# Transformer layer with forgetting and sparse attention and gated feed-forward network

A Trainium2 kernel in Tile, and a series of changes to it. Each change is traced through the code, then its result is given.

The first loop loads sixteen slices of the input and of the first weights, splits each into a high and a low float32r part on ScalarE and VectorE, and accumulates products in four PSUM tiles. Projection units then run as generators of 32 steps each, and `weave` interleaves their matmuls with window compression, gates and the attention steps of `attend`. The output projection follows, and then the feed-forward blocks, which are built from factored block products whose parts are kept in SBUF and partly in DRAM. Tiles share slots by tag: a tile takes a slot at its first write and waits until the earlier tile in that slot has had all its accesses. Data dependencies order the engines, and `keep_in_program_order` fixes chosen instructions further.

## The inputs

The reference program's inputs, by name, type and shape:

~~~text
x: float32 [1, 512, 2048]
attn_norm: float32 [1, 2048]
w_in: float32 [1, 2048, 5664]
fox_forget_bias: float32 [1, 8]
fox_q_norm: float32 [1, 128]
fox_k_norm: float32 [1, 128]
nsa_q_norm: float32 [1, 128]
cmp_k_norm: float32 [1, 128]
slc_k_norm: float32 [1, 128]
win_k_norm: float32 [1, 128]
cmp_pos_k: float32 [1, 32, 128]
cmp_pos_v: float32 [1, 32, 128]
cmp_w_k: float32 [1, 32, 128, 128]
cmp_w_v: float32 [1, 32, 128, 128]
w_out: float32 [1, 2048, 2048]
ffn_norm: float32 [1, 2048]
w_gate: float32 [1, 2048, 5632]
w_up: float32 [1, 2048, 5632]
w_down: float32 [1, 5632, 2048]
~~~

## The kernel

This version passes the check below. Parts that the changes do not touch are left out, as marked.

~~~python
from contextlib import ExitStack
import concourse.bass as bass
import concourse.tile as tile
from concourse import mybir
from concourse._compat import with_exitstack
from concourse.masks import make_identity
F32 = mybir.dt.float32
FR = mybir.dt.float32r
AF = mybir.ActivationFunctionType
OP = mybir.AluOpType
AX = mybir.AxisListType
PSUM = bass.MemoryType.PSUM
PACE = mybir.DependencyInfo(mybir.DependencyClass.Sync, mybir.DependencyReason.DATA)
P = 128
D = 2048
T = 512
NK = D // P
HD = 128
NH = 8
NB = T // P
DFF = 5632
NF = DFF // P
NJ = NF // 2
NG = 4
HALF = 8
SCALE = HD ** -0.5
EPS = 1e-6
BIG = 1e30
FAR = 1e33
V_FQ, V_FK, V_NQ, V_CK, V_SK, V_WK = range(6)
V_AN = 6
V_FN = V_AN + NK
V_PK = V_FN + NK
V_PV = V_PK + 32
V_N = V_PV + 32
POFF = (0, 128, 384, 768)
TOFF = (0, 512, 1024, 896)
PROD = ((1, 2, 0, 0), (6, 1, 1, 0), (0, 0, 2, 0), (5, 5, 0, 1), (3, 4, 1, 1), (4, 3, 2, 1), (2, 6, 3, 0))
FORM = 2 * 7 * 256
OFF_BIG = (0,) * 16
OFF_FORM = 48
SHIFT = 8
SKEW = 48
UW = 4 * T + 64
KT = T + 32
FIN = 7
WSLOT = 2 * HALF * P + P
DOWN1 = ((2, 2, 0, 0), (0, 0, 0, 1), (1, 3, 1, 0), (3, 1, 1, 1))
DOWN2 = ((2, 2, 1, 0), (0, 1, 0, 0), (1, 0, 0, 1))
UNITS = 2 * NJ
NOX = 8
WARM = 8
@with_exitstack
def hybrid_layer(ctx: ExitStack, tc: tile.TileContext, xT, vec, ffb, wfirst, wgate, win, cmpw, wout, wgu, wdn, out):
    nc = tc.nc
    pinned = [False]
    def pin(ins):
        return tc.keep_in_program_order(ins) if pinned[0] else ins
    def tt(*args, op):
        return pin(nc.vector.tensor_tensor(*args, op=op))
    def act(*args, **kw):
        return pin(nc.scalar.activation(*args, **kw))
    def load(dst, src):
        return pin(nc.sync.dma_start(dst, src))
    pers = ctx.enter_context(tc.tile_pool(name="pers", bufs=1))
    att = ctx.enter_context(ExitStack())
    ctx.enter_context(tc.tile_pool(name="pad", bufs=1, side="right")).tile([P, 112], F32, name="pad")
    wst_ = ctx.enter_context(ExitStack())
    wpl = wst_.enter_context(tc.tile_pool(name="wpl", bufs=1, side="right"))
    oxp = att.enter_context(tc.tile_pool(name="oxp", bufs=1))
    ap_ = att.enter_context(tc.tile_pool(name="att", bufs=1))
    ps = ctx.enter_context(tc.tile_pool(name="ps", bufs=1, space=PSUM))
    nc.scalar.preload_act_table_set("natural_log_exp_and_others")
    vt = pers.tile([P, V_N], F32, name="vt")
    bigm = pers.tile([P, 16 * 2 * T + 128], FR, name="bigm")
    def big(i):
        at = i * 2 * T + OFF_BIG[i]
        return bigm[:, at:at + 2 * T].rearrange("p (s t) -> p s t", s=2)
    dr = ctx.enter_context(tc.tile_pool(name="dr", bufs=1, space=bass.MemoryType.DRAM))
    wsum = [dr.tile([P, 2, T], F32, name=f"wsum{u}") for u in range(UNITS)]
# ... lines 81 to 89 left out
    def sum_weights(after):
        step = next(wsums, None)
        if step is not None:
            d = nc.gpsimd.dma_start(step[0], step[1], **step[2])
            tc.add_manual_dep(d.ins, after.ins.name, PACE)
    def ftile(name):
        return pers.tile([P, T], F32, tag="f", name=name, bufs=4)
    def split(dst, src, scale=None, neg=None):
        if scale is None:
            act(dst[:, 0], src, AF.Copy)
            tt(dst[:, 1], src, dst[:, 0].bitcast(F32), op=OP.subtract)
        else:
            nc.scalar.activation(dst[:, 0], src, AF.Copy, scale=scale)
            nc.vector.scalar_tensor_tensor(dst[:, 1], src, scale, dst[:, 0].bitcast(F32),
                                           op0=OP.mult, op1=OP.subtract)
    def load_w(src, name, skew=0):
        n = src.shape[-1]
        st = wpl.tile([P, HALF * P], F32, tag="ws", name=f"ws_{name}", bufs=3)
        load(st[:, :n], src)
        wp = wpl.tile([P, WSLOT], FR, tag="wp", name=f"wp_{name}", bufs=2)
        wp = wp[:, skew:skew + 2 * HALF * P].rearrange("p (s c) -> p s c", s=2)
        split(wp[:, :, :n], st[:, :n])
        return wp
    def mm3(o, lh, ll, rh, rl, start, stop):
        nc.tensor.matmul(o, lh, rh, start=start, stop=False)
        nc.tensor.matmul(o, lh, rl, start=False, stop=False)
        nc.tensor.matmul(o, ll, rh, start=False, stop=stop)
    def run(steps):
        for _ in steps:
            pass
    def weave(main, sides, at=0):
        done = [0] * len(sides)
        for i, _ in enumerate(main, at + 1):
            for s, (lo, hi, n, gen) in enumerate(sides):
                while done[s] < n and i >= lo + (hi - lo) * done[s] / n:
                    next(gen, None)
                    done[s] += 1
    def gemm_steps(o, srcs, mov, name):
        k = 0
        for j, src in enumerate(srcs):
            wp = load_w(src, f"{name}_{j}")
            for kk in range(src.shape[-1] // P):
                s = slice(kk * P, (kk + 1) * P)
                mm3(o, wp[:, 0, s], wp[:, 1, s], mov[k][:, 0, :], mov[k][:, 1, :],
                    k == 0, k == len(mov) - 1)
                k += 1
                yield
        assert k == len(mov)
    def gemm(*args):
        run(gemm_steps(*args))
    nc.scalar.dma_start(vt, vec)
    def v1(i):
        return vt[:, i:i + 1]
    ident = pers.tile([P, P], F32, name="ident")
    make_identity(nc, ident)
    onesf = ftile("onesf")[:, :P]
    nc.vector.memset(onesf, 1.0)
    ones = pers.tile([P, P], FR, name="ones")
    nc.vector.tensor_copy(ones, onesf)
    def rsqrt(dst, src, n, tmp):
        nc.scalar.activation(dst, src, AF.Ln, scale=1.0 / n, bias=EPS)
        nc.scalar.activation(dst, dst, AF.Exp, scale=-0.5)
        nc.scalar.activation(tmp, dst, AF.Square)
        nc.vector.scalar_tensor_tensor(tmp, src, n * EPS, tmp, op0=OP.add, op1=OP.mult)
        nc.vector.tensor_scalar(tmp, tmp, -0.5 / n, 1.5, op0=OP.mult, op1=OP.add)
        nc.vector.tensor_tensor(dst, dst, tmp, op=OP.mult)
    def colsum(o, src, fr):
        split(fr, src)
        nc.tensor.matmul(o, ones, fr[:, 0], start=True, stop=False)
        nc.tensor.matmul(o, ones, fr[:, 1], start=False, stop=True)
    xg = []
    acc = pers.tile([P, T], F32, name="acc")
    rstd = pers.tile([P, T], F32, name="rstd")
    def row_rstd(name):
        fr = ap_.tile([P, 2, T], FR, tag="fr", name=f"fr_{name}")
        o = ps.tile([P, T], F32, tag="m", name=f"ps_{name}")
        colsum(o, acc, fr)
        rsqrt(rstd, o, float(D), ftile(f"tmp_{name}"))
    dc = ap_.tile([P, NB, 32], F32, name="dc")
    nc.gpsimd.iota(dc, pattern=[[P, NB], [-16, 32]], base=-31, channel_multiplier=1, allow_small_or_imprecise_dtypes=True)
    mc = ap_.tile([P, NB, 32], F32, name="mc")
    nc.vector.tensor_scalar(mc, dc, 0.0, None, op0=OP.is_ge)
    nc.gpsimd.affine_select(dc, dc, pattern=[[P, NB], [-16, 32]], compare_op=OP.is_ge, fill=FAR, base=-31, channel_multiplier=1)
    gneg = ap_.tile([P, 2], F32, name="gneg")
    nc.vector.tensor_scalar_mul(gneg[:, 0:1], v1(V_FQ), -SCALE)
    nc.vector.tensor_scalar_mul(gneg[:, 1:2], v1(V_NQ), -SCALE)
    nproj = [0]
    live = {}
    rT = ap_.tile([P, NB], F32, name="rT")
    e2 = ap_.tile([P, NB], F32, name="e2")
    def token_rstd():
        o = ps.tile([P, T], F32, tag="m", name="ps_rT")
        for i in range(NB):
            nc.tensor.transpose(o[:, i * P:(i + 1) * P], rstd[:, i * P:(i + 1) * P], ident)
        nc.vector.tensor_copy(rT, o[:, ::P])
        nc.vector.tensor_tensor(e2, rT, rT, op=OP.mult)
        nc.vector.reciprocal(e2, e2)
        nc.vector.tensor_scalar_mul(e2, e2, HD * EPS)
    def scaled(z, name):
        t = oxp.tile([P, T], F32, tag="ox", name=f"t_{name}", bufs=NOX)
        nc.vector.tensor_tensor(t, z, rstd, op=OP.mult)
        return t
    def unit(z, name, src, per, width, n, done):
        groups = len(z)
        for j in range(NK // per):
            wp = load_w(src[j], f"{name}_{j}", SKEW)
            for g in range(groups):
                for kk in range(per):
                    k = j * per + kk
                    w = slice(kk * width, kk * width + n)
                    for b in range(NB // groups):
                        c = slice((g * NB // groups + b) * P, (g * NB // groups + b + 1) * P)
                        o = z[g][:, b]
                        nc.tensor.matmul(o, xg[k][:, 0, c], wp[:, 0, w], start=(k == 0 and b == 0), stop=False,
                                         skip_group_check=True)
                        nc.tensor.matmul(o, xg[k][:, 0, c], wp[:, 1, w], start=False, stop=False, skip_group_check=True)
                        nc.tensor.matmul(o, xg[k][:, 1, c], wp[:, 0, w], start=False, stop=(k == NK - 1),
                                         skip_group_check=True)
                    if groups == 2 or kk % 2:
                        yield
                if j == NK // per - 1:
                    done(g)
    def pair_steps(name, done):
        i = nproj[0]
        nproj[0] += 1
        z = [ps.tile([P, 2, 2 * P], F32, tag="g", name=f"ps_{name}{g}", bufs=2) for g in range(2)]
        yield from unit(z, name, win[i], 4, 2 * P, 2 * P, lambda g: done(g, z[g]))
    def spare(name, dtype=F32):
        return oxp.tile([P, 5 * T], dtype, tag="x5", name=name)
    def spare_unit(name):
        return spare(name, FR)
    def unit_tile(name):
        return ap_.tile([P, UW], FR, tag="u", name=name, bufs=4)
    def normed(na, nb, ga, gb, tile=unit_tile):
        t = ap_.tile([P, NB, 2, P], F32, tag="tk", name=f"t_{na}")
        st = ap_.tile([P, 3, NB, 2], F32, tag="sn", name=f"sn_{na}", bufs=2)
        w, y, v = st[:, 0], st[:, 1], st[:, 2]
        def done(g, z):
            c = slice(2 * g, 2 * g + 2)
            nc.scalar.activation(t[:, c].rearrange("p b a d -> p b (a d)"), z, AF.Copy)
            sq = ftile(f"sq_{na}{g}")
            nc.scalar.activation(sq, z.rearrange("p b c -> p (b c)"), AF.Square)
            nc.vector.tensor_reduce(w[:, c], sq.rearrange("p (b a d) -> p b a d", b=2, a=2), axis=AX.X, op=OP.add)
        yield from pair_steps(na, done)
        def finish():
            nc.vector.tensor_tensor(w, w, e2[:, :, None].to_broadcast([P, NB, 2]), op=OP.add)
            nc.scalar.activation(y, w, AF.Ln, scale=1.0 / HD)
            nc.scalar.activation(y, y, AF.Exp, scale=-0.5)
            nc.vector.scalar_tensor_tensor(v, w, -0.5 / HD, y, op0=OP.mult, op1=OP.mult)
            nc.vector.tensor_tensor(v, v, y, op=OP.mult)
            nc.vector.scalar_tensor_tensor(y, v, 1.5, y, op0=OP.add, op1=OP.mult)
            nc.vector.tensor_tensor(t, t, y[:, :, :, None].to_broadcast([P, NB, 2, P]), op=OP.mult)
            yield
            r = tile(na)
            at = [r[:, a * 2 * T:(a + 1) * 2 * T].rearrange("p (s t) -> p s t", s=2) for a in range(2)]
            if na[:2] == "ks":
                kc = r[:, :2 * KT].rearrange("p (s t) -> p s t", s=2)
                live["kc" + na[2:]], live["kt" + na[2:]] = kc, r
                at = [kc[:, :, 32:], r[:, 2 * KT:].rearrange("p (s t) -> p s t", s=2)]
                if na == "ks1":
                    nc.scalar.activation(kc[:, :, :32], Kc[:, :, 32:].bitcast(F32), AF.Copy)
            for a, (name, gain) in enumerate(((na, ga), (nb, gb))):
                o = ps.tile([P, T], F32, tag="t", name=f"nT_{name}", bufs=2)
                for i in range(NB):
                    nc.tensor.transpose(o[:, i * P:(i + 1) * P], t[:, i, a, :], ident)
                d = at[a]
                split(d, o, gain)
                live[name] = d
                yield
        live["finish"] = finish()
    def stream(units):
        behind = iter(())
        for steps in units:
            for i, _ in enumerate(steps):
                if i in (FIN, FIN + 2):
                    next(behind, None)
                yield
            behind = live.pop("finish", iter(()))
            next(behind, None)
        live["finish"] = behind
    def split_values(r, i, z):
        nc.scalar.activation(r[:, 0, i], z, AF.Copy, scale=rT[:, i:i + 1])
        nc.vector.scalar_tensor_tensor(r[:, 1, i], z, rT[:, i:i + 1], r[:, 0, i].bitcast(F32), op0=OP.mult, op1=OP.subtract)
    def value_tile(na, nb):
        r = unit_tile(na)[:, :4 * T].rearrange("p (s b c) -> p s b c", s=2, b=NB)
        live[na], live[nb] = r[:, :, :, :P], r[:, :, :, P:]
        return r
    def values(na, nb):
        r = []
        def done(g, z):
            if not r:
                r.append(value_tile(na, nb))
            for b in range(2):
                split_values(r[0], 2 * g + b, z[:, b])
        yield from pair_steps(na, done)
    def values_and_gates(na, nb):
        z = [ps.tile([P, 1, 2 * P + 32], F32, tag=tag, name=f"ps_fg{i}", bufs=2) for i, tag in enumerate(("g", "g", "s", "s"))]
        r = []
        def done(i):
            if not r:
                r.append(value_tile(na, nb))
            split_values(r[0], i, z[i][:, 0, :2 * P])
            nc.vector.tensor_scalar_mul(tf[:, i], z[i][:, 0, 2 * P:], rT[:, i:i + 1])
        yield from unit(z, "fg", wgate, 2, 3 * P, 2 * P + 32, done)
    def both_keys(kt, x):
        first = x * KT
        second = 2 * KT + x * T - 32
        a = kt[:, first:first + P + 32]
        return bass.AP(tensor=a.tensor, offset=a.offset, ap=[a.ap[0], [second - first, 2], [1, P + 32]])
    class Branch:
        def __init__(self, name, q, k, v, nbs, gcol):
            self.name, self.q, self.k, self.v, self.nbs, self.gcol = name, q, k, v, nbs, gcol
        def scores(self):
            name, q, k = self.name, self.q, self.k
            self.p = p = ap_.tile([P, 1280], F32, tag="p", name=f"p_{name}", bufs=2)
            st = ap_.tile([P, 3, NB], F32, tag="st", name=f"st_{name}", bufs=4)
            for i in reversed(range(NB)):
# ... lines 307 to 309 left out
                if i == 0 and self.kc is not None:
                    if self.start:
                        live["m"] = ps.tile([P, T], F32, tag="m", name=f"m_{name}")
# ... lines 313 to 317 left out
                elif self.kc is not None and self.start and i < NB - 1:
                    s = ps.tile([P, T], F32, tag="s", name=f"s_{name}{i}", bufs=2)
# ... lines 320 to 322 left out
                elif i == 0:
                    s = ps.tile([P, T], F32, tag="s", name=f"s_{name}{i}", bufs=2)
# ... lines 325 to 330 left out
                else:
                    s = ps.tile([P, T], F32, tag="s", name=f"s_{name}{i}", bufs=2)
# ... lines 333 to 346 left out
        def transposes(self):
            name, p = self.name, self.p
            self.pt = pt = ap_.tile([P, 2, 1280], FR, tag="pt", name=f"pt_{name}")
            for js in ((0,), (1, 3), (2,)):
                b = ps.tile([P, T], F32, tag="t", name=f"pT_{name}{js[0]}", bufs=2)
# ... lines 352 to 368 left out
    def keep(h, o):
# ... lines 370 to 376 left out
        elif h < NH - 1:
            oT[h] = ap_.tile([P, 2 * T], F32, tag=("fr", "tk")[h - NH + 3], name=f"o{h}")[:, :T]
        else:
            oT[h] = oxp.tile([P, T], F32, tag="ox", name=f"o{h}", bufs=NOX)
        nc.scalar.activation(oT[h], o, AF.Copy)
    def windows(which, pos):
        for half in range(2):
            if half == 0:
                xb = (ap_.tile([P, 2 * 1280], FR, tag="pt", name=f"xb_{which}") if which == "kc" else spare_unit(f"xb_{which}"))
            else:
                xb = unit_tile(f"xb_{which}")
                nc.vector.tensor_scalar_mul(xb[:, 4 * T:4 * T + 16], ident[:, :16], 0.0)
            live[which, half] = xb
            at = xb[:, :4 * T].rearrange("p (l s g n) -> p s g l n", l=16, s=2, g=2)
            for g in range(2):
                tmp = ftile(f"xt_{which}{half}{g}").rearrange("p (l n) -> p l n", l=16)
                pv = vt[:, pos + 16 * half:pos + 16 * half + 16, None].to_broadcast([P, 16, 32])
                nc.vector.tensor_tensor(tmp, tokens[which][g].rearrange("p (n l) -> p l n", l=16), pv, op=OP.add)
                nc.scalar.activation(at[:, 0, g], tmp, AF.Copy)
                nc.vector.tensor_tensor(at[:, 1, g], tmp, at[:, 0, g].bitcast(F32), op=OP.subtract)
                yield
    def window(which, l):
        at = l % 16 * P + l // 16
        return live[which, l // 16][:, at:at + P]
    def compress(which):
        z = ps.tile([P, 2, P], F32, tag="m", name=f"z_{which}")
        wi = 0 if which == "kc" else 4
        for b in range(8):
            st = oxp.tile([P, T], F32, tag="ox", name=f"ws_{which}{b}", bufs=NOX)
            nc.sync.dma_start(st, cmpw[wi + b // 2, :, b % 2 * T:(b % 2 + 1) * T])
            wp = ap_.tile([P, 2, T], FR, tag="p", name=f"wp_{which}{b}", bufs=2)
            split(wp, st)
            for jj in range(4):
                l = 4 * b + jj
                nc.tensor.matmul(z, window(which, l), wp[:, :, jj * P:(jj + 1) * P], start=(l == 0), stop=(l == 31))
                yield
        keep_z = ap_.tile([P, NB, 32], F32, tag="ct", name=f"zs_{which}", bufs=2)
        r = keep_z[:64].rearrange("p b c -> p (b c)")
        nc.scalar.activation(r, z[64:, 0], AF.Copy)
        nc.vector.tensor_tensor(r, r, z[:64, 0], op=OP.add)
        nc.vector.tensor_tensor(r, r, z[:64, 1], op=OP.add)
        if which == "kc":
            zks = ftile("zks")[:64, :P]
            ss = ap_.tile([64, 4], F32, name="ss")
            nc.scalar.activation(zks, r, AF.Square, accum_out=ss[:, 0:1])
            rsqrt(ss[:, 1:2], ss[:, 0:1], float(HD), ss[:, 2:3])
            nc.vector.tensor_scalar_mul(zks, r, ss[:, 1:2])
            yield
            zkT = ps.tile([P, 64], F32, tag="t", name="zkT", bufs=2)
            nc.tensor.transpose(zkT, zks, ident[:64, :64])
            split(Kc, zkT, v1(V_CK))
            nc.scalar.activation(live["kc0"][:, :, :32], Kc[:, :, :32].bitcast(F32), AF.Copy)
        else:
            yield
            hl = ap_.tile([P, 2, P], FR, tag="p", name="Vhl", bufs=2)[:64]
            nc.scalar.activation(hl[:, 0], r, AF.Copy)
            nc.vector.tensor_tensor(hl[:, 1], r, hl[:, 0].bitcast(F32), op=OP.subtract)
            yield
            for g in range(2):
                c = slice(32 * g, 32 * g + 32)
                for to, part in enumerate((0, 0, 1)):
                    nc.scalar.activation(Vc[32 * to:32 * to + 32, g], hl[c, part].bitcast(F32), AF.Copy)
                    yield
    def compressed(h, q, t):
# ... lines 441 to 448 left out
        st = ap_.tile([P, 3, NB], F32, tag="st", name=f"stc{h}", bufs=4)
# ... lines 450 to 460 left out
        pc = ap_.tile([P, NB, 3, 32], F32, tag="pc", name=f"pc{h}")
        nc.scalar.activation(pc, t[:, :, None, :].to_broadcast([P, NB, 3, 32]), AF.Copy)
        yield
        b = ps.tile([P, T], F32, tag="t", name=f"pcT{h}", bufs=2)
        for i in range(NB):
            nc.tensor.transpose(b[:96, i * P:(i + 1) * P], pc[:, i].rearrange("p r c -> p (r c)"), ident)
        pt = ap_.tile([P, T], FR, tag="fr", name=f"ptc{h}")
# ... lines 468 to 472 left out
    gate = ap_.tile([P, NB, 24], F32, name="gate")
    tf = ap_.tile([P, NB, 32], F32, name="tf")
    ncq = ap_.tile([P, NB, NH], F32, name="ncq")
    Kc = ap_.tile([P, 2, 64], FR, name="Kc")
    Vc = ap_.tile([96, 2, P], FR, name="Vc")
    cumd = dr.tile([NH, T], F32, name="cumd")
    tokens = {}
    def gates():
        bf = ap_.tile([P, NH], F32, name="bf")
        nc.sync.dma_start(bf, bass.AP(tensor=ffb.tensor, offset=ffb.offset, ap=[[0, P], [1, NH]]))
        nc.scalar.activation(gate, tf[:, :, 8:32], AF.Exp, scale=-1.0)
        nc.vector.tensor_scalar_add(gate, gate, 1.0)
        nc.vector.reciprocal(gate, gate)
        lf = ap_.tile([P, 3, NB, NH], F32, name="lf")
        nc.vector.tensor_tensor(lf[:, 0], tf[:, :, 0:8], bf[:, None, :].to_broadcast([P, NB, NH]), op=OP.add)
        nc.vector.scalar_tensor_tensor(lf[:, 1], lf[:, 0], -1.0, lf[:, 0], op0=OP.mult, op1=OP.min)
        nc.scalar.activation(lf[:, 1], lf[:, 1], AF.Exp)
        nc.scalar.activation(lf[:, 1], lf[:, 1], AF.Ln, bias=1.0)
        nc.vector.scalar_tensor_tensor(lf[:, 2], lf[:, 0], 0.0, lf[:, 1], op0=OP.min, op1=OP.subtract)
        lfr = ap_.tile([P, 2, NB, NH], FR, name="lfr")
        split(lfr, lf[:, 2])
        tri = ap_.tile([P, T], FR, tag="fr", name="tri")
        trif = ftile("trif")
        nc.vector.memset(trif, 1.0)
        nc.gpsimd.affine_select(trif, trif, pattern=[[1, T]], compare_op=OP.is_ge, fill=0.0, base=0, channel_multiplier=-1)
        nc.vector.tensor_copy(tri, trif)
        yield
        cu = ps.tile([P, T], F32, tag="m", name="ps_cum")
        for j in range(NB):
            for hl in range(2):
                nc.tensor.matmul(cu[:NH, j * P:], lfr[:, hl, j, :], tri[:, :T - j * P],
                                 start=(j == 0 and hl == 0), stop=(j == NB - 1 and hl == 1))
        yield
        cum = ftile("cum")
        nc.vector.tensor_copy(cum[:NH], cu[:NH])
        nc.sync.dma_start(cumd, cum[:NH])
        yield
        tq = ps.tile([P, NB, NH], F32, tag="t", name="ps_cq", bufs=2)
        for i in range(NB):
            nc.tensor.transpose(tq[:, i, :], cum[:NH, i * P:(i + 1) * P], ident[:NH, :NH])
        nc.vector.tensor_scalar_mul(ncq, tq, -1.0)
    def slopes(h):
        nb = ap_.tile([P, T], F32, tag="nb", name=f"nb{h}", bufs=2)
        nc.gpsimd.iota(nb, pattern=[[-1, T]], base=384, channel_multiplier=1, allow_small_or_imprecise_dtypes=True)
        nc.gpsimd.tensor_scalar(nb, nb, 2.0 ** -(h + 1), 0.0, op0=OP.mult, op1=OP.add)
        nc.gpsimd.affine_select(nb, nb, pattern=[[-1, T]], compare_op=OP.is_ge, fill=FAR, base=384, channel_multiplier=1)
        live[f"nb{h}"] = nb
    def forget_row(h):
        if h < NH:
            live[f"ck{h}"] = ck = ap_.tile([P, T], F32, tag="ck", name=f"ckb{h}")
            nc.sync.dma_start(ck, cumd[h:h + 1, :].to_broadcast([P, T]))
    def branches(first, last):
        for h in range(first, last):
            if h < NH:
                g = h // 4
                q = live.pop(f"qn{h}")
                if h == 0:
                    slopes(0)
                nb = live.pop(f"nb{h}")
                for b, c in (("s", 1), ("w", 2)):
                    br = Branch(f"{b}{h}", q, live[f"k{b}{g}"], f"v{b}{g}", lambda i: nb[:, T - P * (i + 1):], 3 * h + c)
                    br.head, br.start, br.stop, br.kc, br.kt = NH + h, b == "s", b == "w", live[f"kc{g}"], live[f"kt{g}"]
                    if b == "s":
                        br.ct = ap_.tile([P, NB, 32], F32, tag="ct", name=f"ct{h}", bufs=2)
                        live[f"c{h}"] = compressed(h, q, br.ct)
                    br.side = live[f"c{h}"]
                    br.more = (lambda: slopes(h + 1)) if b == "s" and h < NH - 1 else (lambda: None)
                    yield br
            else:
                f = h - NH
                q, k = live.pop(f"qf{f}"), live.pop(f"kf{f}")
                if f == 0:
                    forget_row(0)
                ck = live.pop(f"ck{f}")
                def nbs(i):
                    n = P * (i + 1)
                    nb = ap_.tile([P, T], F32, tag="nb", name=f"nbf{f}{i}", bufs=2)
                    nc.gpsimd.tensor_scalar(nb[:, :n], ck[:, :n], ncq[:, i, f:f + 1], 1.0, op0=OP.add, op1=OP.mult)
                    nc.gpsimd.affine_select(nb[:, n - P:n], nb[:, n - P:n], pattern=[[-1, P]], compare_op=OP.is_ge,
                                            fill=BIG, base=0, channel_multiplier=1)
                    return nb[:, :n]
                br = Branch(f"f{f}", q, k, f"vf{f}", nbs, None)
                br.head, br.start, br.stop, br.side, br.kc = f, True, True, iter(()), None
                br.more = lambda: forget_row(f + 1)
                yield br
    def attend(brs):
        def products(b):
            if b.start:
                live["o"] = ps.tile([P, T], F32, tag="o", name=f"o_{b.name}")
            c = b.pv(live["o"], b.start, b.stop)
            for _ in range(3):
                next(c)
            yield
            run(c)
            if b.start and not b.stop:
                next(b.side)
                return
            keep(b.head, live["o"])
            yield
        last = None
        for b in brs:
            a = b.scores()
            t = last.transposes() if last else iter(())
            for n in range(4):
                next(a)
                next(t, None)
                if n == 0:
                    b.more()
                if n == 3 and not b.start:
                    next(b.side)
                if n != 2 or not b.start:
                    yield
                if n == 3 and b.start and b.head >= NH:
                    next(b.side)
                    yield
            if last:
                yield from products(last)
            last = b
        t = last.transposes()
        next(t)
        next(t)
        yield
        run(t)
        yield
        yield from products(last)
    def chain(*gens):
        for g in gens:
            yield from g
    def nsa_q(h):
        return normed(f"qn{h}", f"qn{h + 1}", gneg[:, 1:2], gneg[:, 1:2], spare_unit if h % 4 == 0 else unit_tile)
    def fox_qk(h):
        return normed(f"qf{h}", f"kf{h}", gneg[:, 0:1], v1(V_FK))
    def fox_v(h):
        return values(f"vf{h}", f"vf{h + 1}")
    def nsa_k(g):
        return normed(f"ks{g}", f"kw{g}", v1(V_SK), v1(V_WK))
    first = [ps.tile([P, T], F32, tag=tag, name=f"ps_first{i}", bufs=2) for i, tag in enumerate("sstt")]
    early = spare("early")
    warm = ps.tile([P, NB, P], F32, tag="g", name="warm", bufs=2)
    for i in range(WARM):
        tc.keep_in_program_order(nc.tensor.matmul(warm, ones, ones[:, None, :].to_broadcast([P, NB, P]), start=True, stop=True))
    def square(k, xs):
        if k == 0:
            tc.keep_in_program_order(nc.scalar.activation(acc, xs, AF.Square))
        else:
            sq = ftile(f"sq{k}")
            nc.scalar.activation(sq, xs, AF.Square)
            nc.vector.tensor_tensor(acc, acc, sq, op=OP.add)
    for k in range(NK):
        xs = oxp.tile([P, T], F32, tag="ox", name=f"x_{k}", bufs=NOX)
        nc.sync.dma_start(xs, xT[k])
        ws = early[:, k % 5 * T:(k % 5 + 1) * T]
        nc.sync.dma_start(ws, wfirst[k])
        t = big(k)
        wp = wpl.tile([P, WSLOT], FR, tag="wp", name=f"w0p_{k}", bufs=2)
        wp = wp[:, :2 * HALF * P].rearrange("p (s c) -> p s c", s=2)
        cs = [slice(j * P, (j + 1) * P) for j in range(4)]
        if k == 0:
            g = v1(V_AN)
            order0 = tc.keep_in_program_order
            order0(nc.scalar.activation(t[:, 0], xs, AF.Copy, scale=g))
            order0(nc.vector.tensor_copy(wp[:, 0, :T], ws))
            order0(nc.vector.tensor_tensor(wp[:, 1, :T], ws, wp[:, 0, :T].bitcast(F32), op=OP.subtract))
            order0(nc.vector.scalar_tensor_tensor(t[:, 1], xs, g, t[:, 0].bitcast(F32), op0=OP.mult, op1=OP.subtract))
            for wl, xl in ((0, 0), (1, 0), (0, 1)):
                for j in range(4):
                    order0(nc.tensor.matmul(first[j], wp[:, wl, cs[j]], t[:, xl], start=not wl + xl, stop=False))
        else:
            split(t, xs, v1(V_AN + k))
            split(wp[:, :, :T], ws)
            for j in range(4):
                mm3(first[j], wp[:, 0, cs[j]], wp[:, 1, cs[j]], t[:, 0], t[:, 1], False, k == NK - 1)
            if k == 1:
                square(0, xg_in)
            square(k, xs)
        xg_in = xs
        xg.append(t)
    k0 = nsa_k(0)
    next(k0)
    row_rstd("r1")
    def unload():
        token_rstd()
        yield
        for j, which in enumerate(("kc", "vc")):
            tokens[which] = []
            for g in range(2):
                tokens[which].append(scaled(first[2 * j + g], f"{which}{g}"))
                yield
    order = list(range(NH, 2 * NH)) + list(range(NH))
    om = []
    def out_split():
        t = big(len(om))
        split(t, oT[order[len(om)]])
        om.append(t)
    def out_splits():
        for _ in range(8):
            out_split()
            yield
    U = 32
    units = [k0, values_and_gates("vs0", "vw0"), nsa_q(0), nsa_q(2), nsa_k(1), nsa_q(4), values("vs1", "vw1"), nsa_q(6),
             fox_qk(0), fox_v(0)]
    for h in range(0, NH - 2, 2):
        units += [fox_qk(h + 1), fox_qk(h + 2), fox_v(h + 2)]
    units.append(fox_qk(NH - 1))
    rest = attend(branches(0, 2 * NH))
    plan = [(2, 30, 9, chain(unload(), windows("kc", V_PK))), (26, 42, 4, windows("vc", V_PV)),
            (34, 62, 36, compress("kc")), (66, 105, 52, chain(gates(), compress("vc")))]
    first_score = 3 * U + FIN + 4
    plan.append((first_score, 10 * U, 8 * 9 + 7 * 2, rest))
    for a, b in ((10.05, 11.25), (11.35, 12.55), (12.6, 14.25), (14.35, 15.55), (15.6, 17.25), (17.35, 18.55), (18.6, 20)):
        plan.append((a * U, b * U, 5, rest))
    plan.append((19 * U + 17, 20 * U, 8, out_splits()))
    weave(stream(units), plan)
    x1steps = {}
    z = [ps.tile([P, T], F32, tag="g", name=f"po{n}", bufs=2) for n in (0, HALF)]
    def first_outs():
        wp = {}
        for m, k0, k1 in ((0, 0, 8), (1, 0, 8), (0, 8, 14), (1, 8, 12), (0, 14, 16), (1, 12, 16)):
            if k0 % HALF == 0:
                n = m * HALF
                wp[m] = load_w(wout[n, k0 // HALF], f"o{n}_{k0 // HALF}")
            for k in range(k0, k1):
                if k == len(om):
                    out_split()
                c = slice(k % HALF * P, (k % HALF + 1) * P)
                mm3(z[m], wp[m][:, 0, c], wp[m][:, 1, c], om[k][:, 0, :], om[k][:, 1, :], k == 0, k == NK - 1)
                yield
    plan = [(7, 10, 2, live.pop("finish")), (9, 27, 12, rest)]
    weave(first_outs(), plan)
    run(rest)
    att.close()
    ffp = ctx.enter_context(tc.tile_pool(name="ffp", bufs=1, reuse_waits="tile"))
    x1d = [dr.tile([P, T], F32, name=f"x1d{n}") for n in range(NK)]
    ad = [dr.tile([P, 7, 256], F32, name=f"ad{j}") for j in range(NJ)]
    forma = ffp.tile([P, 2 * FORM + OFF_FORM], FR, tag="fa", name="forma", bufs=1)
    formx = ffp.tile([P, 2 * FORM], FR, name="formx")
    formy = ffp.tile([P, 2 * FORM], FR, tag="fy", name="formy", bufs=1)
    def cut(m, at, n):
        return m[:, at:at + n]
# ... lines 712 to 715 left out
    def form_sums(raw):
        tt(raw[:, 3:5], raw[:, 7:8].to_broadcast([P, 2, 256]), raw[:, 0:3:2], op=OP.subtract)
        tt(raw[:, 5], raw[:, 4], raw[:, 0], op=OP.subtract)
        tt(raw[:, 6], raw[:, 5], raw[:, 1], op=OP.add)
    def form_parts(pair, raw):
        split(forms[pair].rearrange("p s f t -> p s (f t)"), raw[:, 0:7].rearrange("p f t -> p (f t)"))
    def x1_steps(m):
        pair, second = m // 2, m % 2
        n = pair + HALF * second
        xr = ftile(f"xr{n}")
        load(xr, xT[n])
        t = ftile(f"x1_{n}")
        yield
        tt(t, live["z"], xr, op=OP.add)
        pin(nc.scalar.dma_start(x1d[n], t))
        if not second:
            live["raw"] = ffp.tile([P, 8, 256], F32, tag="r", name=f"raw{pair}", bufs=2)
# ... lines 733 to 748 left out
    for m in range(2, NK):
        n = m // 2 + HALF * (m % 2)
        z = ps.tile([P, T], F32, tag="g", name=f"po{n}", bufs=2)
# ... lines 752 to 770 left out
    fpl = ctx.enter_context(tc.tile_pool(name="fpl", bufs=1, side="right", reuse_waits="tile"))
    cb = fpl.tile([P, 4, T], F32, name="cb")
    fpl.tile([P, WSLOT - 4 * T], F32, name="between")
    ca = fpl.tile([P, 4, T], F32, name="ca")
    cc = fpl.tile([P, 2, T], F32, name="cc")
    cslots = [ca[:, 0:2], ca[:, 2:4], cc]
    asum = cb.rearrange("p a t -> p (a t)").rearrange("p (f t) -> p f t", f=8)
    def ctile():
        cslots.append(cslots.pop(0))
        return cslots[-1]
    raws = {}
    ORDER = list(range(2 * NJ * NG))
    ORDER[-2:] = ORDER[:-3:-1]
    def fetch(i):
# ... lines 785 to 788 left out
        else:
            pool, tag, bufs = (fpl, "r0", 1) if i == 0 or i % 3 == 2 else (ffp, "r", 2)
            r = pool.tile([P, 8, 256], F32, tag=tag, name=f"r{i}", bufs=bufs)
        raws[i] = r
        load(r[:, 0:4].rearrange("p f c -> p (f c)"), wgu[i // NG % 2, i // NG // 2, ORDER[i] % NG])
    def sums(i):
        r = raws[i]
        tt(r[:, 4:6], r[:, 1:3], r[:, 0:1].to_broadcast([P, 2, 256]), op=OP.add)
        tt(r[:, 6], r[:, 4], r[:, 2], op=OP.add)
        tt(r[:, 7], r[:, 6], r[:, 3], op=OP.add)
# ... lines 799 to 809 left out
    def parts(i):
        run(part_steps(i))
    def halves(x):
        return x.rearrange("p (h t) -> p h t", h=2)
    def both(x):
        return x[:, None].to_broadcast([P, 2, 256])
# ... lines 816 to 837 left out
    def gate_out(j, q):
        yield from evict(q, f"g{j}")
        g = live[f"g{j}"]
        tt(g, g, rstd[:, None, :].to_broadcast([P, 2, T]), op=OP.mult)
        yield
        act(g, g, AF.Silu)
        yield
# ... lines 845 to 855 left out
    WAT = [(formx, 80)] + [(bigm, i * 32 * P) for i in range(3)]
    AAT = [(formx, 33 * P), (bigm, 96 * P + OFF_FORM), (bigm, 112 * P + OFF_FORM)]
    RING = [(fpl, "r0", 1), (ffp, "r", 2), (ffp, "r", 2)]
    raww, rawa, ahead = {}, {}, {}
    turn = [0, 0]
    def fetch2(dst, src):
        d = nc.sync.dma_start(dst, src)
        tc.keep_in_program_order(d)
        return d
    def t2(j):
        m, at = (live["fa"], j - 8) if 8 <= j < 16 else (live["fy"], j if j < 8 else j - 8)
        return cut(m, at * T, T)
    def pass_of(i):
        return i // (2 * NJ), i // NJ % 2, i % NJ
    def load_w(i):
        p, second, j = pass_of(i)
        u = p * NJ + j
        if not second and j < 2:
            r = cut(live["fa"], 4 * j * T, 4 * T)
        else:
            pool, tag, bufs = RING[turn[0] % 3]
            turn[0] += 1
            r = pool.tile([P, 4 * T], F32, tag=tag, name=f"wd{i}", bufs=bufs)
        raww[i] = r
        if second:
            fetch2(r[:, :T], wdn[u, :, 2 * T:3 * T])
        else:
            fetch2(r[:, :2 * T], wdn[u, :, :2 * T])
            yield
            fetch2(r[:, 2 * T:], wsum[u].rearrange("p f c -> p (f c)"))
        yield
    def load_a(i):
# ... lines 888 to 892 left out
        if i == 2:
            tc.add_manual_dep(d.ins, live["w0"].ins.name, PACE)
    def split2(dst, src):
        h = act(dst[0], src, AF.Copy)
        tt(dst[1], src, dst[0].bitcast(F32), op=OP.subtract)
        return h
    def keep_t2(i):
        r = raww.pop(i)
        tt(t2(i % NJ), r[:, T:2 * T], r[:, 2 * T:3 * T], op=OP.add)
# ... lines 902 to 921 left out
    SETS = (("s", "s", "t", "o"), ("g", "g", "m", "t"))
    BUFS = {"s": 2, "t": 2, "g": 2, "o": 1, "m": 1}
    LAST = 2 * NJ * NG - 1
# ... lines 925 to 939 left out
    for j in range(NJ):
        for which in range(2):
            q = [ps.tile([P, T], F32, tag=tag, name=f"q{which}{j}_{i}", bufs=BUFS[tag])
                 for i, tag in enumerate(SETS[which])]
            for g in range(NG):
# ... lines 945 to 952 left out
                if i == LAST - 2:
                    live["fa"] = ffp.tile([P, 2 * FORM + OFF_FORM], F32, tag="fa", name="rawm", bufs=1)
# ... lines 955 to 989 left out
    live["fy"] = ffp.tile([P, 2 * FORM], F32, tag="fy", name="t2m", bufs=1)
    def banks(name, tags):
        return [ps.tile([P, T], F32, tag=tag, name=f"{name}_{i}", bufs=BUFS[tag]) for i, tag in enumerate(tags)]
    kept = [cb, ca]
    def keep1(q, b):
        act(kept[0][:, q], b[0], AF.Copy)
        tt(halves(kept[1][:, q]), halves(b[1]), both(kept[0][:, q, :256]), op=OP.add)
# ... lines 997 to 1006 left out
    def finish_late(q, b):
# ... lines 1008 to 1012 left out
        def residual(i):
            pin(nc.gpsimd.dma_start(acc, x1d[2 * q + i]))
        def put(i):
            tt(y[i], y[i], acc, op=OP.add)
            pin(nc.gpsimd.dma_start(out[2 * q + i], y[i]))
        residual(1)
        tt(s4, s4, y[0][:, 256:], op=OP.add)
        tt(halves(y[1]), halves(y[1]), both(s4), op=OP.subtract)
        yield
        tt(y[0][:, :256], y[0][:, :256], y[1][:, :256], op=OP.subtract)
        tt(y[0], y[0], s62, op=OP.add)
        yield
        tt(y[1], y[1], rstd, op=OP.mult)
        put(1)
        residual(0)
        yield
        tt(y[0], y[0], rstd, op=OP.mult)
        yield
        put(0)
        yield
    def finish(q, b):
        y = [k[:, q] for k in kept]
        n = 8 + 2 * q
        t4, t62 = ftile(f"t4_{q}"), ftile(f"t62_{q}")
        tt(halves(t4), both(b[1][:, :256]), halves(rstd), op=OP.mult)
        tt(y[1], y[1], t4, op=OP.subtract)
        fetch2(out[n + 1], y[1])
        tt(y[0][:, :256], y[0][:, :256], t4[:, :256], op=OP.add)
        yield
        tt(t62, b[0], rstd, op=OP.mult)
        if q < 3:
            tt(y[0], y[0], t62, op=OP.add)
            fetch2(out[n], y[0])
        else:
            for to, dma in ((slice(0, 256), nc.sync), (slice(256, T), nc.scalar)):
                tt(y[0][:, to], y[0][:, to], t62[:, to], op=OP.add)
                pin(dma.dma_start(out[n][:, to], y[0][:, to]))
        yield
    TAGS = ("ss", "to", "gg", "mt")
    for ps_ in range(4):
        p, second = ps_ // 2, ps_ % 2
        b = [banks(f"pd{ps_}{i}", t) for i, t in enumerate(TAGS)]
        prods = DOWN2 if second else DOWN1
        ends = []
        extra = chain(load_w(2 * NJ), load_w(2 * NJ + 1)) if ps_ == 1 else iter(())
        def got(j):
            i = ps_ * NJ + j
            if i not in ahead:
                load_a(i)
                run(load_w(i))
                ahead[i] = splits(i)
                if not second:
                    keep_t2(i)
            return j, *ahead.pop(i)
        def block(js, parts, end=None):
            ws = [got(j) for j in js]
# ... lines 1069 to 1134 left out
def _tiles(w, np):
    k, n = w.shape
    w = w.reshape(2, k // (2 * P), P, n // P, P)
    return np.ascontiguousarray(w.transpose(3, 0, 2, 1, 4)).reshape(n // P, 2, P, -1)
def _blocks(w, np):
    w = w.reshape(2, NG, 2, P, -1, 2, P)
    w = np.stack([w[0, ..., 1, :], w[0, ..., 0, :], w[1, ..., 1, :], w[1, ..., 0, :]])
    return np.ascontiguousarray(w.transpose(4, 1, 3, 0, 2, 5)).reshape(-1, NG, P, 4 * 2 * P)
def kernel(x, attn_norm, w_in, fox_forget_bias, fox_q_norm, fox_k_norm, nsa_q_norm, cmp_k_norm, slc_k_norm,
# ... lines 1144 to 1147 left out
    def f(a):
        return np.asarray(a)[0]
# ... lines 1150 to 1156 left out
    def cols(*names):
        return np.concatenate([wi[:, cut[m] + P * i:cut[m] + P * (i + 1)] for m, i in names], axis=1)
# ... lines 1159 to 1190 left out
    args = [nc.dram_tensor(n, a.shape, mybir.dt.from_np(a.dtype), kind="ExternalInput").ap()
            for n, a in arrays.items()]
    args.append(nc.dram_tensor("out", (NK, P, T), F32, kind="ExternalOutput").ap())
# ... lines 1194 to 1199 left out
~~~

## The check

Each version is built for the chip and then run in the instruction-level simulator with its race detector on. The run must end, and the outputs must be finite and agree with the reference within bounds. A version can fail by a data race (a PSUM bank conflict among them), a semaphore race, a deadlock, NaN or inf, wrong values, a read of memory that it has not written, or a refusal by the build. The simulator fills memory that was never written with NaN and refuses most reads of bytes that still belong to an earlier tile. Tile gives a tile its slot at its first write; tiles of one tag take their slots in the order in which the code first writes them, while other ready work may be reordered; a deadlock over slots is found when the kernel is built.

## Change 1, to the kernel above

~~~diff
--- before.py
+++ after.py
@@ -137,7 +137,11 @@
         assert k == len(mov)
     def gemm(*args):
         run(gemm_steps(*args))
-    nc.scalar.dma_start(vt, vec)
+    x0 = oxp.tile([P, T], F32, tag="ox", name="x_0", bufs=NOX)
+    nc.sync.dma_start(x0, xT[0])
+    early = oxp.tile([P, 5 * T], F32, tag="x5", name="early")
+    nc.scalar.dma_start(early[:, :T], wfirst[0])
+    nc.sync.dma_start(vt, vec)
     def v1(i):
         return vt[:, i:i + 1]
     ident = pers.tile([P, P], F32, name="ident")
@@ -171,8 +175,6 @@
     nc.vector.tensor_scalar(mc, dc, 0.0, None, op0=OP.is_ge)
     nc.gpsimd.affine_select(dc, dc, pattern=[[P, NB], [-16, 32]], compare_op=OP.is_ge, fill=FAR, base=-31, channel_multiplier=1)
     gneg = ap_.tile([P, 2], F32, name="gneg")
-    nc.vector.tensor_scalar_mul(gneg[:, 0:1], v1(V_FQ), -SCALE)
-    nc.vector.tensor_scalar_mul(gneg[:, 1:2], v1(V_NQ), -SCALE)
     nproj = [0]
     live = {}
     rT = ap_.tile([P, NB], F32, name="rT")
@@ -607,7 +609,6 @@
     def nsa_k(g):
         return normed(f"ks{g}", f"kw{g}", v1(V_SK), v1(V_WK))
     first = [ps.tile([P, T], F32, tag=tag, name=f"ps_first{i}", bufs=2) for i, tag in enumerate("sstt")]
-    early = spare("early")
     warm = ps.tile([P, NB, P], F32, tag="g", name="warm", bufs=2)
     for i in range(WARM):
         tc.keep_in_program_order(nc.tensor.matmul(warm, ones, ones[:, None, :].to_broadcast([P, NB, P]), start=True, stop=True))
@@ -645,6 +646,9 @@
             if k == 1:
                 square(0, xg_in)
             square(k, xs)
+            if k == 1:
+                nc.vector.tensor_scalar_mul(gneg[:, 0:1], v1(V_FQ), -SCALE)
+                nc.vector.tensor_scalar_mul(gneg[:, 1:2], v1(V_NQ), -SCALE)
         xg_in = xs
         xg.append(t)
     k0 = nsa_k(0)
@@ -1035,9 +1039,9 @@
         n = 8 + 2 * q
         t4, t62 = ftile(f"t4_{q}"), ftile(f"t62_{q}")
         tt(halves(t4), both(b[1][:, :256]), halves(rstd), op=OP.mult)
-        tt(y[1], y[1], t4, op=OP.subtract)
+        pin(nc.gpsimd.tensor_tensor(y[1], y[1], t4, op=OP.subtract))
+        tt(y[0][:, :256], y[0][:, :256], t4[:, :256], op=OP.add)
         fetch2(out[n + 1], y[1])
-        tt(y[0][:, :256], y[0][:, :256], t4[:, :256], op=OP.add)
         yield
         tt(t62, b[0], rstd, op=OP.mult)
         if q < 3:
~~~

The change issues loads of `x0`, `early[:, :T]` and `vt` at the start, computes `gneg` inside the first loop, and moves one subtraction in `finish` to GpSimd. Two things are to be checked: whether the loop's own loads of `x_0` and `early[:, :T]` are compatible with the earlier ones in slots and order, and whether `y[1]` is complete before `fetch2` stores it.

`x0` is the first tile of tag `ox`, and only its own load touches it, so it is free once that load has landed. The loop takes sixteen more tiles from `NOX` = 8 slots: `x_7` needs the slot of `x0`, and `x_8` that of the loop's own `x_0`, last read by `square(0, xg_in)` at `k == 1`. `early` is one tile throughout; `early[:, :T]` receives `wfirst[0]` twice. The Trainium skill (DMA: Bandwidth & Descriptors) gives only the completion semaphore as order between two DMAs, and the dependency between the two writes supplies that wait. The reads at `k == 0` follow both. `vt` is loaded before any use of `v1`, and `gneg` is written long before `finish` reads it.

`y[1]` is a part of `ca` and `t4` an `f` tile, both in SBUF, which GpSimd can access; the PSUM operand `b[1]` is read by the VectorE product only. The subtraction writes `y[1]` and `fetch2` reads it, so the store waits for GpSimd's completion. The addition between them writes `y[0]` alone.

Verdict: it passes the check.

Result: the version passed the check.

## Change 2, on top of change 1

~~~diff
--- before.py
+++ after.py
@@ -620,10 +620,13 @@
             nc.scalar.activation(sq, xs, AF.Square)
             nc.vector.tensor_tensor(acc, acc, sq, op=OP.add)
     for k in range(NK):
-        xs = oxp.tile([P, T], F32, tag="ox", name=f"x_{k}", bufs=NOX)
-        nc.sync.dma_start(xs, xT[k])
         ws = early[:, k % 5 * T:(k % 5 + 1) * T]
-        nc.sync.dma_start(ws, wfirst[k])
+        if k:
+            xs = oxp.tile([P, T], F32, tag="ox", name=f"x_{k}", bufs=NOX)
+            nc.sync.dma_start(xs, xT[k])
+            nc.sync.dma_start(ws, wfirst[k])
+        else:
+            xs = x0
         t = big(k)
         wp = wpl.tile([P, WSLOT], FR, tag="wp", name=f"w0p_{k}", bufs=2)
         wp = wp[:, :2 * HALF * P].rearrange("p (s c) -> p s c", s=2)
~~~

The change makes the first loop iteration use the `x0` and `early[:, :T]` loaded at the start instead of loading both again. Two things are to be checked: whether `early[:, :T]` holds `wfirst[0]` from its load until the reads at `k == 0` are done, and whether `x0` keeps its `ox` slot until `square(0, xg_in)` has read it.

The scalar-queue load near the top writes `wfirst[0]` into `early[:, :T]`. At `k == 0`, `ws` is that slice, and its readers are the `tensor_copy` into `wp[:, 0, :T]` and the subtraction into `wp[:, 1, :T]`. Both depend on the load through the tile. The loads of trips 1 to 4 write columns from `T` to `5 * T`. The slice is written again at `k == 5`, after both reads in the code, so that load waits for them. Tag `x5` has one slot, and its next tile is `xb_vc`, first written at i = 26 of `weave`, after the loop. The slice therefore holds `wfirst[0]` for as long as it is read.

`x0` and `x_1` to `x_7` fill the `NOX` = 8 slots of `ox`. The readers of `x0` are the copy into `t[:, 0]`, the `scalar_tensor_tensor` into `t[:, 1]` and, because `xg_in = xs`, `square(0, xg_in)` in trip 1. The next tile that needs a slot is `x_8`, loaded in trip 8. Its load follows all three reads and waits for them, so the slot is kept.

Verdict: it passes the check.

Result: the version passed the check.

## Change 3, on top of change 2

~~~diff
--- before.py
+++ after.py
@@ -617,8 +617,8 @@
             tc.keep_in_program_order(nc.scalar.activation(acc, xs, AF.Square))
         else:
             sq = ftile(f"sq{k}")
-            nc.scalar.activation(sq, xs, AF.Square)
-            nc.vector.tensor_tensor(acc, acc, sq, op=OP.add)
+            pin(nc.scalar.activation(sq, xs, AF.Square))
+            pin(nc.vector.tensor_tensor(acc, acc, sq, op=OP.add))
     for k in range(NK):
         ws = early[:, k % 5 * T:(k % 5 + 1) * T]
         if k:
@@ -642,7 +642,10 @@
                 for j in range(4):
                     order0(nc.tensor.matmul(first[j], wp[:, wl, cs[j]], t[:, xl], start=not wl + xl, stop=False))
         else:
-            split(t, xs, v1(V_AN + k))
+            pinned[0] = True
+            g = v1(V_AN + k)
+            pin(nc.scalar.activation(t[:, 0], xs, AF.Copy, scale=g))
+            pin(nc.vector.scalar_tensor_tensor(t[:, 1], xs, g, t[:, 0].bitcast(F32), op0=OP.mult, op1=OP.subtract))
             split(wp[:, :, :T], ws)
             for j in range(4):
                 mm3(first[j], wp[:, 0, cs[j]], wp[:, 1, cs[j]], t[:, 0], t[:, 1], False, k == NK - 1)
@@ -650,8 +653,9 @@
                 square(0, xg_in)
             square(k, xs)
             if k == 1:
-                nc.vector.tensor_scalar_mul(gneg[:, 0:1], v1(V_FQ), -SCALE)
-                nc.vector.tensor_scalar_mul(gneg[:, 1:2], v1(V_NQ), -SCALE)
+                pin(nc.vector.tensor_scalar_mul(gneg[:, 0:1], v1(V_FQ), -SCALE))
+                pin(nc.vector.tensor_scalar_mul(gneg[:, 1:2], v1(V_NQ), -SCALE))
+            pinned[0] = False
         xg_in = xs
         xg.append(t)
     k0 = nsa_k(0)
~~~

The change keeps the splits, squares, `acc` additions and `gneg` products of the first loop in program order for `k` above 0. Two things are to be checked: whether the pinned order lets every wait for a slot of `wp`, `f` and `ox` end, and whether `pinned[0]` covers only the instructions of this loop and is False for the code after it.

In trip `k` ScalarE is fixed to write `t[:, 0]`, then `wp[:, 0]`, then `sq`, and VectorE to write `t[:, 1]`, then `wp[:, 1]`, then `acc`. `wp` has two slots: `w0p_k` needs the twelve matmuls of trip `k - 2`, which read only operands of that trip and write the `first` tiles held for the whole loop. `f` has four slots, the first taken by `onesf`: `sq4` needs the copy of `onesf` into `ones` before the loop, and from trip 5, `sq{k}` needs the `acc` addition of trip `k - 4`. `ox` has eight: `x_8` needs `square(0, xg_in)` of trip 1, and later tiles need reads of trip `k - 8`. VectorE waits for ScalarE within a trip, while ScalarE waits for VectorE only for an earlier trip or for code before the loop. Every wait points to earlier code, so no circle forms and each ends.

`pinned[0] = True` opens the `else` branch and `pinned[0] = False` is its last line. No generator is advanced between them, so none runs while the flag is set. The matmuls do not call `pin`, the loop's loads call `nc.sync.dma_start` directly, and trip 0 uses `order0`. `next(k0)` and `row_rstd("r1")` come after the loop and see False.

Verdict: it passes the check.

Result: the version passed the check.

## Change 4, on top of change 2

~~~diff
--- before.py
+++ after.py
@@ -580,11 +580,9 @@
                 next(t, None)
                 if n == 0:
                     b.more()
-                if n == 3 and not b.start:
-                    next(b.side)
-                if n != 2 or not b.start:
+                if n != 2:
                     yield
-                if n == 3 and b.start and b.head >= NH:
+                if n == (3 if b.start else 2) and b.head >= NH:
                     next(b.side)
                     yield
             if last:
@@ -609,16 +607,17 @@
     def nsa_k(g):
         return normed(f"ks{g}", f"kw{g}", v1(V_SK), v1(V_WK))
     first = [ps.tile([P, T], F32, tag=tag, name=f"ps_first{i}", bufs=2) for i, tag in enumerate("sstt")]
-    warm = ps.tile([P, NB, P], F32, tag="g", name="warm", bufs=2)
+    early = spare("early")
+    warm = ps.tile([P, P], F32, tag="g", name="warm", bufs=2)
     for i in range(WARM):
-        tc.keep_in_program_order(nc.tensor.matmul(warm, ones, ones[:, None, :].to_broadcast([P, NB, P]), start=True, stop=True))
+        tc.keep_in_program_order(nc.tensor.matmul(warm, ones, ones, start=True, stop=True))
     def square(k, xs):
         if k == 0:
             tc.keep_in_program_order(nc.scalar.activation(acc, xs, AF.Square))
         else:
             sq = ftile(f"sq{k}")
-            nc.scalar.activation(sq, xs, AF.Square)
-            nc.vector.tensor_tensor(acc, acc, sq, op=OP.add)
+            pin(nc.scalar.activation(sq, xs, AF.Square))
+            pin(nc.vector.tensor_tensor(acc, acc, sq, op=OP.add))
     for k in range(NK):
         ws = early[:, k % 5 * T:(k % 5 + 1) * T]
         if k:
@@ -642,7 +641,10 @@
                 for j in range(4):
                     order0(nc.tensor.matmul(first[j], wp[:, wl, cs[j]], t[:, xl], start=not wl + xl, stop=False))
         else:
-            split(t, xs, v1(V_AN + k))
+            pinned[0] = True
+            g = v1(V_AN + k)
+            pin(nc.scalar.activation(t[:, 0], xs, AF.Copy, scale=g))
+            pin(nc.vector.scalar_tensor_tensor(t[:, 1], xs, g, t[:, 0].bitcast(F32), op0=OP.mult, op1=OP.subtract))
             split(wp[:, :, :T], ws)
             for j in range(4):
                 mm3(first[j], wp[:, 0, cs[j]], wp[:, 1, cs[j]], t[:, 0], t[:, 1], False, k == NK - 1)
@@ -650,8 +652,9 @@
                 square(0, xg_in)
             square(k, xs)
             if k == 1:
-                nc.vector.tensor_scalar_mul(gneg[:, 0:1], v1(V_FQ), -SCALE)
-                nc.vector.tensor_scalar_mul(gneg[:, 1:2], v1(V_NQ), -SCALE)
+                pin(nc.vector.tensor_scalar_mul(gneg[:, 0:1], v1(V_FQ), -SCALE))
+                pin(nc.vector.tensor_scalar_mul(gneg[:, 1:2], v1(V_NQ), -SCALE))
+            pinned[0] = False
         xg_in = xs
         xg.append(t)
     k0 = nsa_k(0)
~~~

The change moves a step of `b.side` in `attend`, allocates `early` just before the first loop, shrinks the warm-up matmuls and pins the loop's splits and squares. Two things are to be checked: whether the `early[:, :T]` read at `k == 0` is the memory that the load of `wfirst[0]` wrote, and whether `compressed` still advances in step with the scores and products around it.

The name `early` is bound twice. The first tile, of tag `x5`, receives `wfirst[0]` in `early[:, :T]` from the scalar queue near the top. The new line `early = spare("early")`, just before the loop, binds the name to a second tile of that tag. `ws` is a slice of this second tile, and its load stands under `if k:`. At `k == 0` that load is skipped, and `order0(nc.vector.tensor_copy(wp[:, 0, :T], ws))` reads columns 0 to `T`. The second tile's first write is the load of trip 1, into columns `T` to `2 * T`; columns 0 to `T` are first written in trip 5. The load at the top belongs to the other tile, so no dependency ties the read to it. The copy reads memory that its tile has never had written.

`b.side` still advances three times for each head from `NH` up: at n = 3 of the `s` branch, at n = 2 instead of n = 3 of the `w` branch, and in `products`. Each such branch still yields four times. The loop comes before `attend`, so the read of `early` is met first.

Verdict: it reads memory that it has not written, or goes out of bounds.

Result: the version read memory that it had not written, or went out of bounds.

~~~text
RuntimeError: Attempt to read data for sbuf tensor early_159 (id: 25) accessed memory that's uninitialized
~~~

## Change 5, on top of change 2

~~~diff
--- before.py
+++ after.py
@@ -617,8 +617,8 @@
             tc.keep_in_program_order(nc.scalar.activation(acc, xs, AF.Square))
         else:
             sq = ftile(f"sq{k}")
-            nc.scalar.activation(sq, xs, AF.Square)
-            nc.vector.tensor_tensor(acc, acc, sq, op=OP.add)
+            pin(nc.scalar.activation(sq, xs, AF.Square))
+            pin(nc.vector.tensor_tensor(acc, acc, sq, op=OP.add))
     for k in range(NK):
         ws = early[:, k % 5 * T:(k % 5 + 1) * T]
         if k:
@@ -642,7 +642,10 @@
                 for j in range(4):
                     order0(nc.tensor.matmul(first[j], wp[:, wl, cs[j]], t[:, xl], start=not wl + xl, stop=False))
         else:
-            split(t, xs, v1(V_AN + k))
+            pinned[0] = True
+            g = v1(V_AN + k)
+            pin(nc.scalar.activation(t[:, 0], xs, AF.Copy, scale=g))
+            pin(nc.vector.scalar_tensor_tensor(t[:, 1], xs, g, t[:, 0].bitcast(F32), op0=OP.mult, op1=OP.subtract))
             split(wp[:, :, :T], ws)
             for j in range(4):
                 mm3(first[j], wp[:, 0, cs[j]], wp[:, 1, cs[j]], t[:, 0], t[:, 1], False, k == NK - 1)
@@ -650,8 +653,9 @@
                 square(0, xg_in)
             square(k, xs)
             if k == 1:
-                nc.vector.tensor_scalar_mul(gneg[:, 0:1], v1(V_FQ), -SCALE)
-                nc.vector.tensor_scalar_mul(gneg[:, 1:2], v1(V_NQ), -SCALE)
+                pin(nc.vector.tensor_scalar_mul(gneg[:, 0:1], v1(V_FQ), -SCALE))
+                pin(nc.vector.tensor_scalar_mul(gneg[:, 1:2], v1(V_NQ), -SCALE))
+            pinned[0] = False
         xg_in = xs
         xg.append(t)
     k0 = nsa_k(0)
@@ -683,7 +687,7 @@
     units.append(fox_qk(NH - 1))
     rest = attend(branches(0, 2 * NH))
     plan = [(2, 30, 9, chain(unload(), windows("kc", V_PK))), (26, 42, 4, windows("vc", V_PV)),
-            (34, 62, 36, compress("kc")), (66, 105, 52, chain(gates(), compress("vc")))]
+            (34, 62, 36, compress("kc")), (66, 96, 40, chain(gates(), compress("vc")))]
     first_score = 3 * U + FIN + 4
     plan.append((first_score, 10 * U, 8 * 9 + 7 * 2, rest))
     for a, b in ((10.05, 11.25), (11.35, 12.55), (12.6, 14.25), (14.35, 15.55), (15.6, 17.25), (17.35, 18.55), (18.6, 20)):
@@ -694,16 +698,16 @@
     z = [ps.tile([P, T], F32, tag="g", name=f"po{n}", bufs=2) for n in (0, HALF)]
     def first_outs():
         wp = {}
-        for m, k0, k1 in ((0, 0, 8), (1, 0, 8), (0, 8, 14), (1, 8, 12), (0, 14, 16), (1, 12, 16)):
-            if k0 % HALF == 0:
-                n = m * HALF
-                wp[m] = load_w(wout[n, k0 // HALF], f"o{n}_{k0 // HALF}")
-            for k in range(k0, k1):
-                if k == len(om):
-                    out_split()
-                c = slice(k % HALF * P, (k % HALF + 1) * P)
-                mm3(z[m], wp[m][:, 0, c], wp[m][:, 1, c], om[k][:, 0, :], om[k][:, 1, :], k == 0, k == NK - 1)
-                yield
+        for k0, k1 in ((0, 8), (8, 14), (14, 16)):
+            for m, n in enumerate((0, HALF)):
+                if k0 % HALF == 0:
+                    wp[m] = load_w(wout[n, k0 // HALF], f"o{n}_{k0 // HALF}")
+                for k in range(k0, k1):
+                    if k == len(om):
+                        out_split()
+                    c = slice(k % HALF * P, (k % HALF + 1) * P)
+                    mm3(z[m], wp[m][:, 0, c], wp[m][:, 1, c], om[k][:, 0, :], om[k][:, 1, :], k == 0, k == NK - 1)
+                    yield
     plan = [(7, 10, 2, live.pop("finish")), (9, 27, 12, rest)]
     weave(first_outs(), plan)
     run(rest)
@@ -1042,9 +1046,9 @@
         n = 8 + 2 * q
         t4, t62 = ftile(f"t4_{q}"), ftile(f"t62_{q}")
         tt(halves(t4), both(b[1][:, :256]), halves(rstd), op=OP.mult)
-        pin(nc.gpsimd.tensor_tensor(y[1], y[1], t4, op=OP.subtract))
+        tt(y[1], y[1], t4, op=OP.subtract)
+        fetch2(out[n + 1], y[1])
         tt(y[0][:, :256], y[0][:, :256], t4[:, :256], op=OP.add)
-        fetch2(out[n + 1], y[1])
         yield
         tt(t62, b[0], rstd, op=OP.mult)
         if q < 3:
~~~

The change pins the first loop's splits and squares, shortens the plan for `gates` and `compress("vc")`, reorders `first_outs`, and returns a subtraction in `finish` to VectorE. Two things are to be checked: whether 40 steps of `chain(gates(), compress("vc"))` write all of `Vc` that `compressed` reads, and whether each `oT` is written before `out_split` reads it in the new order.

`gates` yields three times. `compress("vc")` yields 32 times among its matmuls, once after summing `keep_z`, once after `hl`, and once after each of six copies into `Vc`, 40 in all. The chain thus has 43 yields, and `weave` calls it 40 times. Calls 1 to 3 go to `gates`; the other 37 reach 32 + 1 + 1 + 3 yields of `compress`. Only the three copies with `g` = 0 are emitted. The chain is held by `plan` alone and nothing drains it, so `Vc[:, 1]` never gets a writer. `branches` makes `compressed` for heads 4 to 7 too, whose group is `h // 4` = 1, and their compressed values come from memory never written.

The first `weave` gives `rest` 86 + 35 = 121 steps, which end with `keep` of head 5. In the second plan its steps 5 and 9 keep heads 6 and 7 at i = 15 and 21. The new order splits `oT[0]` to `oT[5]` for steps 17 to 22 and `oT[6]` and `oT[7]` for steps 29 and 30, so that place holds.

Verdict: it reads memory that it has not written, or goes out of bounds.

Result: the version read memory that it had not written, or went out of bounds.

~~~text
RuntimeError: Attempt to read data for sbuf tensor Vc_153 (id: 24) accessed memory that's uninitialized
~~~

## Change 6, to the kernel above

~~~diff
--- before.py
+++ after.py
@@ -137,7 +137,6 @@
         assert k == len(mov)
     def gemm(*args):
         run(gemm_steps(*args))
-    nc.scalar.dma_start(vt, vec)
     def v1(i):
         return vt[:, i:i + 1]
     ident = pers.tile([P, P], F32, name="ident")
@@ -622,7 +621,11 @@
         xs = oxp.tile([P, T], F32, tag="ox", name=f"x_{k}", bufs=NOX)
         nc.sync.dma_start(xs, xT[k])
         ws = early[:, k % 5 * T:(k % 5 + 1) * T]
-        nc.sync.dma_start(ws, wfirst[k])
+        if k == 0:
+            nc.scalar.dma_start(ws, wfirst[k])
+            nc.sync.dma_start(vt, vec)
+        else:
+            nc.sync.dma_start(ws, wfirst[k])
         t = big(k)
         wp = wpl.tile([P, WSLOT], FR, tag="wp", name=f"w0p_{k}", bufs=2)
         wp = wp[:, :2 * HALF * P].rearrange("p (s c) -> p s c", s=2)
@@ -645,6 +648,9 @@
             if k == 1:
                 square(0, xg_in)
             square(k, xs)
+            if k == 1:
+                nc.vector.tensor_scalar_mul(gneg[:, 0:1], v1(V_FQ), -SCALE)
+                nc.vector.tensor_scalar_mul(gneg[:, 1:2], v1(V_NQ), -SCALE)
         xg_in = xs
         xg.append(t)
     k0 = nsa_k(0)
@@ -1035,9 +1041,9 @@
         n = 8 + 2 * q
         t4, t62 = ftile(f"t4_{q}"), ftile(f"t62_{q}")
         tt(halves(t4), both(b[1][:, :256]), halves(rstd), op=OP.mult)
-        tt(y[1], y[1], t4, op=OP.subtract)
+        pin(nc.gpsimd.tensor_tensor(y[1], y[1], t4, op=OP.subtract))
+        tt(y[0][:, :256], y[0][:, :256], t4[:, :256], op=OP.add)
         fetch2(out[n + 1], y[1])
-        tt(y[0][:, :256], y[0][:, :256], t4[:, :256], op=OP.add)
         yield
         tt(t62, b[0], rstd, op=OP.mult)
         if q < 3:
~~~

The change moves the load of `vt` into the first loop iteration, puts `wfirst[0]` on the scalar queue, adds `gneg` products at `k == 1`, and moves one subtraction in `finish` to GpSimd. Two things are to be checked: whether every read of `vt` through `v1` follows its load in program order, and whether `y[1]` is complete before `fetch2` stores it.

Below `gneg = ap_.tile([P, 2], F32, name="gneg")` two VectorE products read `v1(V_FQ)` and `v1(V_NQ)`, columns 0 and 2 of `vt`. These lines stay where they were. The load of `vt` above `v1` is deleted, and the only one left is `nc.sync.dma_start(vt, vec)` in trip 0 of the loop, which stands later in the code. Dependencies follow the order of the code, so the load waits for the two reads and the reads wait for no write. The first product therefore reads `vt` while nothing has written it. The products added at `k == 1` follow the load and overwrite both columns of `gneg` before any `finish` uses them. The final values of `gneg` do not depend on that first read; the rule against reading unwritten memory is what breaks.

`y[1]` is a part of `ca` and `t4` an `f` tile, both in SBUF, so GpSimd may take them. The subtraction writes `y[1]` and `fetch2` reads it, so the store waits for GpSimd's completion. That place holds, and it stands at the end of the kernel, long after the read of `vt`.

Verdict: it reads memory that it has not written, or goes out of bounds.

Result: the version read memory that it had not written, or went out of bounds.

~~~text
RuntimeError: Attempt to read data for sbuf tensor vt_75 (id: 6) accessed memory that's uninitialized
~~~
